# A change to a kernel

A Trainium2 kernel in Tile. Each change is traced through the code before it is run; then its result is given, and at the end why.

## The inputs

From the reference program:

~~~python
D_MODEL = 2048
BATCH = 1
SEQ = 512
DEPTH = 1
N_META = 16
CONV_K = 4
GDN_HEADS = 8
GDN_DK = 128
GDN_DV = 128
GDN_CHUNK = 64
GLA_HEADS = 4
GLA_DK = 128
GLA_DV = 256
GLA_CHUNK = 16
GLA_GATE_RANK = 16
GLA_GATE_NORMALIZER = 16.0
GDN_QK = GDN_HEADS * GDN_DK
GDN_V = GDN_HEADS * GDN_DV
GLA_QK = GLA_HEADS * GLA_DK
GLA_V = GLA_HEADS * GLA_DV
MIX_WIDTH = GDN_V + GLA_V
D_FF = -(-8 * D_MODEL // (3 * 256)) * 256
IN_SPLITS = (2 * GDN_QK + GDN_V, GDN_V, GDN_HEADS, GDN_HEADS, GLA_QK, GLA_QK, GLA_V, GLA_V, GLA_GATE_RANK)
D_IN = sum(IN_SPLITS)
IN_OFFSETS = tuple(int(i) for i in np.cumsum(IN_SPLITS)[:-1])
NORM_EPS = 1e-6
kernel_name = "hybrid_gdn_gla_meta_block"
_first_inputs = setup_inputs
_narrow_inputs = setup_inputs
~~~

The reference program's inputs, by name, type and shape:

~~~text
x: float32 [1, 512, 2048]
meta_tokens: float32 [16, 2048]
attn_norm_w: float32 [1, 2048]
w_in: float32 [1, 2048, 7200]
gdn_conv_w: float32 [1, 4, 3072]
gdn_a_log: float32 [1, 8]
gdn_dt_bias: float32 [1, 8]
gdn_norm_w: float32 [1, 128]
gla_gate_w2: float32 [1, 16, 512]
gla_gate_b: float32 [1, 512]
gla_norm_w: float32 [1, 256]
w_out: float32 [1, 2048, 2048]
ffn_norm_w: float32 [1, 2048]
w_gate: float32 [1, 2048, 5632]
w_up: float32 [1, 2048, 5632]
w_down: float32 [1, 5632, 2048]
final_norm_w: float32 [2048]
~~~

## The kernel

This version passes the check below. Parts that the changes do not touch are left out, as marked.

~~~python
import math
from contextlib import ExitStack
import concourse.bass as bass
import concourse.tile as tile
from concourse import mybir
from concourse.masks import make_identity
from concourse._compat import with_exitstack
F32 = mybir.dt.float32
F32R = mybir.dt.float32r
I32 = mybir.dt.int32
AF = mybir.ActivationFunctionType
ALU = mybir.AluOpType
AX = mybir.AxisListType.X
PSUM = bass.MemoryType.PSUM
DRAM = bass.MemoryType.DRAM
P = 128
D = 2048
KT = D // P
NM = 16
T = 512
NT = T // P
L = NM + T
HL = L // 2
DFF = 5632
EPS = 1e-6
GH, DK = 8, 128
LH = 4
O_Q, O_K, O_V, O_Z, O_A = 0, 1024, 2048, 3072, 4096
O_LQ, O_LK, O_LV, O_LR, O_LO = 4112, 4624, 5136, 6160, 7184
NCH = 5
AR = 21
TB = 11
RAW = 2
WB = 3
DMA_NS = (500, 3500)
SEM_NS = 140
WARM = 9
ORDER = "q0 k0 a0 v0 q1 k1 v1 q2 k2 v2 q3 k3 v3 Q0 V0 V1 Q1 V2 V3 z0 z1 z2 z3 R0 R1 R2 R3"
ZC = 1
EAGER = 1
LATE = 3
SPARE = 2
LIM = 6500
SP_CONV = 2
SP_GLA = 2
SQ = 1
SG = 1
INV = 2
PTB = 8
UB = 3
N2S = 22
KBLK = (12, 12, 10, 6, 4)
CS = [NM] + [P] * 4
CO = [0] + [NM + P * i for i in range(4)]
class Clock:
    now = 0.0
    last = None
    dma = 0.0
    chain = 0.0
class Paced:
    def __init__(self, eng, clock, fixed, rate):
        self.eng, self.clock, self.fixed, self.rate = eng, clock, fixed, rate
        self.end = 0.0
    def __getattr__(self, name):
        f, ck = getattr(self.eng, name), self.clock
        def issue(*args, **kw):
            out = kw.get("out", args[0] if args else None)
            if name == "dma_start":
                ck.dma = max(ck.dma + DMA_NS[0], ck.chain + DMA_NS[1])
            elif self.rate is None:
                n = math.prod(out.shape[1:])
                if name == "transpose":
                    cost = max(n / 2.4 + 13, 109)
                elif kw["rhs"].dtype == F32R:
                    cost = max(n / 2.4 + 13, 109)
                else:
                    cost = 2 * max(n / 1.2 + 4, 111)
                ck.now += cost
                ck.chain = max(ck.chain, ck.now) + SEM_NS
            elif hasattr(out, "shape"):
                hop = SEM_NS - 60 if ck.last is not self else 0
                ck.last = self
                self.end = max(self.end, ck.now, ck.chain + hop) + self.fixed + math.prod(out.shape[1:]) / self.rate
                ck.chain = self.end + 60
            return f(*args, **kw)
        return issue
@with_exitstack
def tile_block(
    ctx: ExitStack, tc: tile.TileContext,
    x, meta, attn_w, w_in, conv_w, a_log, dt_bias, gdn_w, w2, gate_b, gla_w,
    w_out, ffn_w, w_gate, w_up, w_down, final_w, out,
):
    nc = tc.nc
    clock = Clock()
    V, A, G, PE, SP = (Paced(*a) for a in (
        (nc.vector, clock, 157, 0.96), (nc.scalar, clock, 210, 1.2), (nc.gpsimd, clock, 200, 0.5),
        (nc.tensor, clock, 0, None), (nc.sync, clock, 0, 1.0)))
    mm = PE.matmul
    LN_EXP = "natural_log_exp_and_others"
    def pool(stack, name, **kw):
        return stack.enter_context(tc.tile_pool(name=name, bufs=kw.pop("bufs", 1), **kw))
    const = pool(ctx, "const")
    wp = pool(ctx, "wp")
    psD = pool(ctx, "psD", bufs=4, space=PSUM)
    psM = pool(ctx, "psM", bufs=4, space=PSUM)
    dram = pool(ctx, "dram", bufs=2, space=DRAM)
    sMx, sAr, sNB, sNA = ExitStack(), ExitStack(), ExitStack(), ExitStack()
    mx = pool(sMx, "mx")
    ar = pool(sAr, "ar", bufs=AR)
    npB = pool(sNB, "npB")
    npA = pool(sNA, "npA", side="right")
    def pd(name):
        return psD.tile([P, 512], F32, name=name, tag="d")
    def pm(name):
        return psM.tile([P, 512], F32, name=name, tag="m")
    live, promised = [0], [0]
    def ta(name, w=L):
        live[0] += 1
        return ar.tile([P, 536], F32, name=name, tag="a")[:, 0:w]
    def tb(name, dt=F32):
        return mx.tile([P, 2, P], dt, name=name, tag="b", bufs=TB)
    def two(ap):
        return ap.rearrange("p (h c) -> p h c", h=2)
    def flat(ap):
        return ap.rearrange("p a b -> p (a b)")
    tasks = []
    lim = [LIM]
    def tick():
        for t in list(tasks):
            if max(V.end, A.end) > clock.now + lim[0]:
                break
            if t[1] <= clock.now:
                step(t)
        clock.chain = clock.now
    def step(t):
        clock.chain = clock.now
        clock.dma = 0.0
        t[1] = math.inf
        try:
            t[1] = (next(t[0]) or 0) + max(clock.chain, clock.dma)
        except StopIteration:
            tasks.remove(t)
    def spawn(gen):
        tasks.append([gen, 0])
    def drain():
        while tasks:
            clock.now += 500
            tick()
    def need(ok):
        stop = clock.now + 1e6
        while not ok():
            assert clock.now < stop
            clock.now += 200
            tick()
    hooks = []
    flags = set()
    def until(f):
        while f not in flags:
            yield
    def free(n):
        live[0] -= n
    def room(n, spare):
        while live[0] + n > AR - spare:
            yield
    def room_now(n):
        promised[0] -= n
        need(lambda: live[0] + n <= AR)
    held = {}
    def acquire(tag, n=1):
        while held.get(tag, 0) >= n:
            yield
        held[tag] = held.get(tag, 0) + 1
    def release(tag):
        held[tag] -= 1
    granules = []
    state = {"dma": 0, "split": 0}
    def grow(i):
        while len(granules) <= i and jobs:
            next_job()
    def fetch(i, eng=A):
        grow(i)
        while state["dma"] <= min(i, len(granules) - 1):
            g = granules[state["dma"]]
            pl, tag, n = g.get("place", (None, "raw", RAW))
            g["raw"] = (pl or wp).tile([P, g["kk"], g["cols"]], F32, name="raw", tag=tag, bufs=n)
            for ap, c in g["loads"]:
                eng.dma_start(out=g["raw"][:, :, c:c + ap.shape[-1]], in_=ap)
            state["dma"] += 1
    def split(i):
        grow(i)
        while state["split"] <= min(i, len(granules) - 1):
            fetch(state["split"])
            g = granules[state["split"]]
            state["split"] += 1
            raw = g.pop("raw")
            if "split" in g:
                g["w"] = g["split"](raw)
                continue
            last_split()
            h = wp.tile([P, g["kk"], g["cols"]], F32R, name="wh", tag="wh", bufs=WB)
            l = wp.tile([P, g["kk"], g["cols"]], F32R, name="wl", tag="wl", bufs=WB)
            A.copy(out=h, in_=raw)
            V.tensor_tensor(out=l, in0=raw, in1=h.bitcast(F32), op=ALU.subtract)
            g["w"] = (h, l)
    def run_granules(a, b):
        for i in range(a, b):
            g = granules[i]
            split(i + WB - 2)
            fetch(i + WB + RAW - 2)
            for n, u in enumerate(g["units"]):
                u(*g["w"])
                clock.chain = clock.now
                if n == (5 if hooks else 0):
                    split(i + WB - 1)
                if hooks:
                    hooks.pop(0)()
                else:
                    tick()
            split(i + WB - 1)
            g.pop("w", None)
            if g["after"]:
                g["after"]()
    A.preload_act_table_set(LN_EXP)
    ident = const.tile([P, P], F32, name="ident")
    make_identity(nc, ident)
    onesR = const.tile([P, P], F32R, name="onesR")
    ones = onesR.bitcast(F32)
    one_c = const.tile([P, 1], F32, name="one_c")
    V.memset(one_c, 1.0)
    V.tensor_copy(out=onesR, in_=one_c.to_broadcast([P, P]))
    eps_c = const.tile([P, 1], F32, name="eps_c")
    V.memset(eps_c, EPS)
    eps_q = const.tile([P, 1], F32, name="eps_q")
    V.memset(eps_q, EPS * DK)
    colA = const.tile([P, P], F32, name="colA")
    colB = const.tile([P, 8], F32, name="colB")
    rowsA, rowsB = flat(tb("rowsA"))[:, 0:P], tb("rowsB")
    rowsB = flat(rowsB)[:, 0:P]
    mt = [mx.tile([P, 4, 2, P], F32, name="nt", tag="nt", bufs=2).rearrange("p a b c -> p (a b c)") for _ in range(2)]
# ... lines 240 to 247 left out
    tri = mx.tile([P, P], F32, name="tri")
    suR = mx.tile([P, P], F32R, name="suR")
    su = suR.bitcast(F32)
    hi64 = mx.tile([P, 1], F32, name="hi64")
    rowm = mx.tile([P, NCH], F32, name="rowm")
    bd32 = mx.tile([P, P], F32, name="bd32")
    lm = {s: mx.tile([P, 64], F32, name=f"lm{s}") for s in (1, 2, 4, 8, 16, 32, 64)}
    alog_b = mx.tile([P, GH], F32, name="alog_b")
    dtb_b = mx.tile([P, GH], F32, name="dtb_b")
    z64 = mx.tile([P, 2, P], F32, name="z64")
    z128 = mx.tile([P, 2, P], F32, name="z128")
    idd = dram.tile([33, 32], F32, name="idd", tag="idd", bufs=1)
    ntms = [mx.tile([32, 2, 32], F32, name=f"ntm{i}") for i in range(2)]
    GROUPS = [(slice(32 * g, 32 * g + 32), slice(0, 32)) for g in range(3)]
    GROUPS += [(slice(96 + 2 * g, 98 + 2 * g), slice(32, 34)) for g in range(3)]
    y0 = mx.tile([102, 11, 32], F32, name="y0")
    def t_consts():
# ... lines 265 to 275 left out
        def blocks(dst, step, w):
            n, m = dst.shape[1:]
            G.affine_select(out=dst, in_=ones[:, 0:n * m].rearrange("p (n m) -> p n m", m=m),
                            pattern=[[-step, n], [0, m]], compare_op=ALU.is_ge, fill=0.0, base=0, channel_multiplier=1)
            G.affine_select(out=dst, in_=dst, pattern=[[step, n], [0, m]], compare_op=ALU.is_ge, fill=0.0,
                            base=w - 1, channel_multiplier=-1)
# ... lines 282 to 301 left out
        V.tensor_copy(out=colB, in_=cps[:, 0:8])
        flags.add("consts")
    def rstd_of(dst, ssq, n):
        A.activation(out=dst, in_=ssq, func=AF.Ln, bias=eps_c[0:ssq.shape[0]], scale=1.0 / n)
        A.activation(out=dst, in_=dst, func=AF.Exp, scale=-0.5)
    def row_bcast(*jobs):
        for _, cols, dg in jobs:
            n, t = cols.shape
            V.tensor_tensor(out=dg[0:n, 0:t * n].rearrange("p (t n) -> p t n", n=n),
                            in0=ident[0:n, None, 0:n].to_broadcast([n, t, n]),
                            in1=cols.unsqueeze(2).to_broadcast([n, t, n]), op=ALU.mult)
        yield
        for dst, cols, dg in jobs:
            n, t = cols.shape
            ps = pm("rb")
            mm(out=ps[:, 0:t * n], lhsT=ones[0:n, :], rhs=dg[0:n, 0:t * n], start=True, stop=True)
            V.tensor_copy(out=dst, in_=ps[:, 0:t * n])
    nA = [npA.tile([P, 8, L], F32R, name=f"nA{i}") for i in range(2)]
    nB = [npB.tile([P, 8, L], F32R, name=f"nB{i}") for i in range(2)]
    def nk(k):
        return [(nA if k < 8 else nB)[i][:, k % 8, :] for i in range(2)]
    R1 = const.tile([P, L], F32, name="R1")
    xv = x.rearrange("b (t p) d -> p (b t) d", p=P)
    ssq = const.tile([P, NT, 4], F32, name="ssq")
    ssm4 = const.tile([NM, 4], F32, name="ssm4")
    ssm = const.tile([NM, 1], F32, name="ssm")
    rs4 = const.tile([P, NT], F32, name="rs4")
    xq = [[ta(f"x{g}_{t}", 512) for t in range(NT)] for g in range(4)]
    def load_x(g):
        for t in range(NT):
            SP.dma_start(out=xq[g][t], in_=xv[:, t, 512 * g:512 * g + 512])
    def n_meta():
        mps = pm("mps")
        for k in range(KT):
            PE.transpose(out=mps[:, NM * k:NM * k + NM], in_=mt[k // 8][0:NM, P * (k % 8):P * (k % 8) + P],
                         identity=ident[0:NM, 0:NM])
        mtmp = flat(tb("mtmp")).rearrange("p (k c) -> p k c", c=NM)
        V.tensor_tensor(out=mtmp, in0=mps[:, 0:256].rearrange("p (k c) -> p k c", c=NM),
                        in1=aw.unsqueeze(2).to_broadcast([P, KT, NM]), op=ALU.mult)
        for i, n in enumerate((nA, nB)):
            A.copy(out=n[0][:, :, 0:NM], in_=mtmp[:, 8 * i:8 * i + 8, :])
            V.tensor_tensor(out=n[1][:, :, 0:NM], in0=mtmp[:, 8 * i:8 * i + 8, :],
                            in1=n[0][:, :, 0:NM].bitcast(F32), op=ALU.subtract)
    n_done = [0]
    def n_tile(k):
        ps = pm("xT")
        for t in range(NT):
            PE.transpose(out=ps[:, P * t:P * t + P], in_=xq[k // 4][t][:, P * (k % 4):P * (k % 4) + P],
                         identity=ident)
        h, l = nk(k)
        A.activation(out=h[:, NM:L], in_=ps, func=AF.Copy, scale=aw[:, k:k + 1])
        V.scalar_tensor_tensor(out=l[:, NM:L], in0=ps, scalar=aw[:, k:k + 1], in1=h[:, NM:L].bitcast(F32),
                               op0=ALU.mult, op1=ALU.subtract)
        n_done[0] = k + 1
    def junk():
        return mx.tile([P, L], F32, name="sg1", tag="sg1", bufs=SG)[:, 0:512]
    def x_sq(g, t):
        A.activation(out=junk(), in_=xq[g][t], func=AF.Square, accum_out=ssq[:, t, g:g + 1])
    def m_sq(g):
        A.activation(out=junk()[0:NM], in_=mt[g // 2][0:NM, 512 * (g % 2):512 * (g % 2) + 512], func=AF.Square,
                     accum_out=ssm4[:, g:g + 1])
    def t_norm():
        V.tensor_reduce(out=rs4, in_=ssq, axis=AX, op=ALU.add)
        V.tensor_reduce(out=ssm, in_=ssm4, axis=AX, op=ALU.add)
        rstd_of(rs4, rs4, D)
        rstd_of(ssm, ssm, D)
        yield
        yield from row_bcast((R1[:, 0:NM], ssm, mx.tile([P, L], F32, name="dg", tag="sg1", bufs=SG)),
                             (R1[:, NM:L], rs4, mx.tile([P, L], F32, name="dg", tag="sq", bufs=SQ)))
        flags.add("R1")
    w_in_v = w_in[0].rearrange("(k p) c -> p k c", p=P)
    def job(loads, evac, full=True, cols=256, mw=P, kk=4, after=None, mid=None, begin=None, hv=None):
# ... lines 374 to 376 left out
        def unit(ct, k, i):
            def f(wh, wl):
# ... lines 379 to 389 left out
                if k == KT - 1:
                    need(lambda: "R1" in flags)
                    for hi, (a, b) in enumerate(hv):
                        evac(ct, bank[ct][hi][0:mw, 0:b - a], a, b)
# ... lines 394 to 399 left out
    def r1_evac(dst):
        def ev(ct, ps, a, b):
            V.tensor_tensor(out=dst[ct][:, a:b], in0=ps, in1=R1[0:ps.shape[0], a:b], op=ALU.mult)
        return ev
    tokc = mx.tile([P, NCH, 32], F32, name="tokc")
    gT = mx.tile([P, NCH, GH], F32, name="gT")
    gTH = mx.tile([P, NCH, GH], F32R, name="gTH")
    gTL = mx.tile([P, NCH, GH], F32R, name="gTL")
    bT = mx.tile([P, NCH, GH], F32, name="bT")
    t1 = mx.tile([P, NCH, GH], F32, name="t1")
    t2 = mx.tile([P, NCH, GH], F32, name="t2")
    nea = mx.tile([P, GH], F32, name="nea")
    exg = mx.tile([P, 3, NCH, GH], F32, name="exg")
    neg_egc = mx.tile([P, NCH, GH], F32, name="neg_egc")
    abT = mx.tile([64, L], F32, name="abT")
    def ab_job():
        hv = [(0, HL), (HL, L)]
        bank = []
        def split_ab(raw):
            w = wp.tile([P, 8, 64], F32R, name="wab", tag="wh", bufs=WB)
            A.copy(out=w[:, :, 0:32], in_=raw)
            V.tensor_tensor(out=w[:, :, 32:64], in0=raw, in1=w[:, :, 0:32].bitcast(F32), op=ALU.subtract)
            return (w,)
        def unit(k):
            def f(w):
                if k == 0:
                    bank.extend(pd("dn") for _ in hv)
                n_h, n_l = nk(k)
                for rows, mov, first in ((32, n_l, False), (64, n_h, False)) if k else ((64, n_h, True), (32, n_l, False)):
                    for ps, (a, b) in zip(bank, hv):
                        mm(out=ps[0:rows, 0:HL], lhsT=w[:, k % 8, 0:rows], rhs=mov[:, a:b], start=first,
                           stop=(k == KT - 1 and rows == 64))
                if k == KT - 1:
                    for ps, (a, b) in zip(bank, hv):
                        V.tensor_tensor(out=abT[:, a:b], in0=ps[0:64, 0:HL], in1=R1[0:64, a:b], op=ALU.mult)
                    spawn(t_ab())
            return f
# ... lines 437 to 440 left out
    def t_ab():
# ... lines 442 to 473 left out
        V.tensor_scalar(out=neg_egc, in0=exg[:, 0], scalar1=-1.0, scalar2=None, op0=ALU.mult)
        flags.add("ab")
    OM = [None] * 16
    mixd = dram.tile([KT, P, T], F32, name="mixd", tag="mixd", bufs=1)
    def t_silu(t, w):
        yield from acquire("sg1", SG)
        sg = mx.tile([P, L], F32, name="sg1", tag="sg1", bufs=SG)[:, 0:w]
# ... lines 481 to 491 left out
    def squares(t, w):
        sH = mx.tile([P, L], F32R, name="sqH", tag="sqH", bufs=SQ)[:, 0:w]
        sL = mx.tile([P, L], F32R, name="sqL", tag="sqL", bufs=SQ)[:, 0:w]
        sq = mx.tile([P, L], F32, name="sq", tag="sq", bufs=SQ)[:, 0:w]
        A.activation(out=sq, in_=t, func=AF.Square)
        A.copy(out=sH, in_=sq)
        yield
        V.tensor_tensor(out=sL, in0=sq, in1=sH.bitcast(F32), op=ALU.subtract)
        return sq, (sH, sL)
    pres = {}
    def gdn_job(j, gi):
        def begin():
            room_now(2)
            pres[j, gi] = [ta("pre", L + 3) for _ in range(2)]
            for p_ in pres[j, gi]:
                G.memset(p_[:, 0:3], 0.0)
        def ev(ct, ps, a, b):
            V.tensor_tensor(out=pres[j, gi][ct][:, 3 + a:3 + b], in0=ps, in1=R1[:, a:b], op=ALU.mult)
        hv = ((NM - 4, 270), (270, L)) if gi == 0 else None
        job([((O_Q, O_K, O_V)[gi] + 256 * j, 256, 0)], ev, begin=begin, hv=hv,
            after=lambda: flags.add(("pre", j, gi)))
    def t_conv(j, gi, h, res):
        t = 8 * gi + 2 * j + h
# ... lines 515 to 529 left out
        if gi < 2:
# ... lines 531 to 547 left out
            release("sq")
        flags.add(("conv", j, gi, h))
    def blk(ap, odd):
        return ap.rearrange("p h (a b c) -> p h a b c", a=2, b=2)[:, :, :, odd, :]
    def t_pair(j):
# ... lines 553 to 557 left out
        for gi in range(2):
            for h in range(2):
                yield from until(("conv", j, gi, h))
        flags.add(("qk", j))
        yield from until("ab")
        dn = dram.tile([38, 32, 32], F32, name="dn", tag="dn")
        dy = dram.tile([34, 33, 32], F32, name="dy", tag="dy")
        yield from acquire("nt", 2)
        nt = mx.tile([P, 4, 2, P], F32, name="nt", tag="nt", bufs=2)
        ntm = ntms[j % 2]
        PTs = []
        def decays(c):
            n = CS[c]
            g2 = []
            for gx in (gTH, gTL):
                t = tb("g2", F32R)
                G.tensor_tensor(out=t[0:n, :, 0:n], in0=tri[0:n, None, 0:n].to_broadcast([n, 2, n]),
                                in1=gx[0:n, c, hs:hs + 2].bitcast(F32).unsqueeze(2).to_broadcast([n, 2, n]),
                                op=ALU.mult)
                g2.append(t)
            return g2
        g2 = decays(0)
        yield
        for c in range(NCH):
# ... lines 582 to 613 left out
            if c > 0:
                pt = mx.tile([P, 2, P], F32, name="pt", tag="pt", bufs=PTB)
# ... lines 616 to 623 left out
            yield
        flags.add(("decays", j))
        for b in range(4):
            SP.dma_start(out=dn[8 * b:8 * b + 8].rearrange("x s c -> s x c"),
                         in_=nt[32 * b:32 * b + 32, :, :, 32 * b:32 * b + 32].rearrange("p c h x -> p (c h) x"))
        yield from acquire("inv")
        bl = mx.tile([102, 32, 32], F32, name="bl", tag="bl")
        y = mx.tile([102, 11, 32], F32, name="y", tag="y")
        tmp = mx.tile([102, 128], F32, name="tmp", tag="tmp")
# ... lines 633 to 645 left out
        yield
        flags.add(("inv", j))
        if j > 0:
            yield from until(("scan", j - 1))
# ... lines 650 to 652 left out
        yc = mx.tile([P, 8, 32], F32, name="yc", tag="yc")
        xc = mx.tile([P, 8, 32], F32, name="xc", tag="xc")
        ym = mx.tile([32, 2, 32], F32, name="ym", tag="ym")
# ... lines 656 to 661 left out
        S = mx.tile([P, 2, P], F32, name="S", tag="S")
        ready = {}
        def prepare(c):
            n, o = CS[c], CO[c]
            if c > 0:
                i = c - 1
                yx = mx.tile([P, 2, 320], F32, name="yx", tag="yx", bufs=2)
# ... lines 669 to 709 left out
        def scan(c):
            n, o = CS[c], CO[c]
            kt, vt, ys = ready.pop(c)
            r = vt
            if c > 0:
# ... lines 715 to 748 left out
        def t_prepare():
            for h in range(2):
                yield from until(("conv", j, 2, h))
            for c in range(NCH):
                if c > 1:
                    yield from until(("scanned", j, c - 2))
                yield from prepare(c)
                yield
                if c == NCH - 1:
                    free(2)
                flags.add(("prepared", j, c))
        spawn(t_prepare())
        for c in range(NCH):
            yield from until(("prepared", j, c))
            yield from scan(c)
            flags.add(("scanned", j, c))
            if c > 0:
                release("pt")
            yield
        flags.add(("scan", j))
        free(2)
        OM[hs:hs + 2] = [t[:, NM:L] for t in q]
# ... lines 771 to 774 left out
    def t_norm_o(tiles):
        ps = None
        for i, t in enumerate(tiles):
            yield from acquire("sq", SQ)
            rs, pair = yield from squares(t, T)
            yield
            if i == 0:
                ps = pm("on")
            for pi, sq in enumerate(pair):
                mm(out=ps, lhsT=onesR, rhs=sq, start=(i == 0 and pi == 0), stop=(i == len(tiles) - 1 and pi == 1))
            if i < len(tiles) - 1:
                release("sq")
        rstd_of(rs, ps, P * len(tiles))
        yield
        for t in tiles:
            V.tensor_tensor(out=t, in0=t, in1=rs, op=ALU.mult)
        release("sq")
        yield
    zss = {}
    def gate_job(base, j, **kw):
        def begin():
            room_now(2)
            zss[base, j] = [ta("zt", T) for _ in range(2)]
        def ev(ct, ps, a, b):
            V.tensor_tensor(out=zss[base, j][ct], in0=ps, in1=R1[:, a:b], op=ALU.mult)
        kw.setdefault("after", lambda: flags.add(("z", base, j)))
        job([((O_Z if base == 0 else O_LR) + 256 * j, 256, 0)], ev, full=False, begin=begin, **kw)
    def t_gate(base, j):
        yield from until(("z", base, j))
        zs = zss.pop((base, j))
        for z in zs:
            yield from t_silu(z, T)
        for i in range(2):
            om = OM[base + 2 * j + i]
            V.scalar_tensor_tensor(out=om, in0=om, scalar=gdnw if base == 0 else colB[:, 1 + i:2 + i], in1=zs[i],
                                   op0=ALU.mult, op1=ALU.mult)
            SP.dma_start(out=mixd[base + 2 * j + i], in_=om)
            yield
        free(4)
        flags.add(("mix", base, j))
    lqk, lvs = {}, {}
    def gla_qk_job(j):
        def beginq():
            room_now(4)
            lqk[j] = [ta("lq", T) for _ in range(2)], [ta("lk") for _ in range(2)]
        def evq(ct, ps, a, b):
            V.scalar_tensor_tensor(out=lqk[j][0][ct], in0=ps, scalar=float(DK) ** -0.5, in1=R1[:, a:b],
                                   op0=ALU.mult, op1=ALU.mult)
        def evk(ct, ps, a, b):
            V.tensor_tensor(out=lqk[j][1][ct][:, a:b], in0=ps, in1=R1[:, a:b], op=ALU.mult)
        job([(O_LQ + 256 * j, 256, 0)], evq, full=False, begin=beginq)
        job([(O_LK + 256 * j, 256, 0)], evk, after=lambda: flags.add(("lk", j)))
    def gla_v_job(h):
        def begin():
            room_now(2)
            lvs[h] = [ta("lv") for _ in range(2)]
        def ev(ct, ps, a, b):
            V.tensor_tensor(out=lvs[h][ct][:, a:b], in0=ps, in1=R1[:, a:b], op=ALU.mult)
        job([(O_LV + 256 * h, 256, 0)], ev, begin=begin, after=lambda: flags.add(("lv", h)))
    def t_gla(h):
        yield from until(("lk", h // 2))
        if h > 0:
            yield from until(("levels", h - 1))
        q, k = (t[h % 2] for t in lqk[h // 2])
        gb = colB[:, 3 + h:4 + h]
        w2h = flat(tb("w2h"))[0:48, 0:DK]
        V.memset(w2h, 0.0)
        for o in (0, 32):
            SP.dma_start(out=w2h[o:o + NM], in_=w2[0, :, DK * h:DK * h + DK])
        yield
        yield from room(4, SP_GLA)
        F, Gx = ta("F"), ta("Gx")
        e = ta("le")
        G.memset(Gx, 0.0)
        for a, b in ((0, HL), (HL, L)):
            ps = pm("lg")
            mm(out=ps[:, 0:HL], lhsT=w2h, rhs=abT[0:48, a:b], start=True, stop=True)
            A.activation(out=e[:, a:b], in_=ps[:, 0:HL], func=AF.Abs, bias=gb)
            V.tensor_scalar(out=F[:, a:b], in0=ps[:, 0:HL], scalar1=gb, scalar2=0.0, op0=ALU.add, op1=ALU.min)
            yield
        A.activation(out=e, in_=e, func=AF.Exp, scale=-1.0)
        A.activation(out=e, in_=e, func=AF.Ln, bias=one_c)
        yield
        V.tensor_tensor(out=F, in0=F, in1=e, op=ALU.subtract)
        free(1)
        sc = ta("sc", T)
        scv = sc.rearrange("p (c x) -> p c x", x=P)
        kx = k[:, NM:L]
        ps = pm("sc")
        for c in range(4):
            mm(out=ps[:, P * c:P * c + P], lhsT=kx[:, P * c:P * c + P], rhs=q[:, P * c:P * c + P],
               start=True, stop=True)
        V.tensor_tensor(out=scv, in0=ps.rearrange("p (c x) -> p c x", x=P),
                        in1=ident[:, None, :].to_broadcast([P, 4, P]), op=ALU.mult)
        yield from acquire("nt", 2)
        kst = mx.tile([P, 4, 2, P], F32, name="nt", tag="nt", bufs=2).rearrange("p a b c -> p (a b c)")
        kss = [kst[:, 0:T], kst[:, T:2 * T]]
        G.memset(kst, 0.0)
        s = 1
        while s <= 64:
            lo = 0 if s <= 8 else NM
            bv = lambda ap, s=s: ap.rearrange("p (n two s) -> p n two s", two=2, s=s)
            cv = lambda ap, s=s: ap.rearrange("p (n s) -> p n s", s=s)
            Fx, Gxx = bv(F[:, NM:L]), bv(Gx[:, NM:L])
            ks = kss[0]
            kss = kss[::-1]
            qe, ke = flat(tb("qe")), flat(tb("ke")) if s > 1 else None
            A.activation(out=cv(qe), in_=Fx[:, :, 1, :], func=AF.Exp, scale=1.0 / 16.0)
            if s > 1:
                A.activation(out=cv(ke), in_=Gxx[:, :, 0, :], func=AF.Exp, scale=1.0 / 16.0)
            V.tensor_tensor(out=cv(qe), in0=bv(q)[:, :, 1, :], in1=cv(qe), op=ALU.mult)
            if s > 1:
                V.tensor_tensor(out=bv(ks)[:, :, 0, :], in0=bv(kx)[:, :, 0, :], in1=cv(ke), op=ALU.mult)
            scored = clock.chain
            Fa, Ga = bv(F[:, lo:L]), bv(Gx[:, lo:L])
            nb = (L - lo) // (2 * s)
            G.tensor_tensor(out=Ga[:, :, 0, :], in0=Ga[:, :, 0, :],
                            in1=Fa[:, :, 1, s - 1:s].to_broadcast([P, nb, s]), op=ALU.add)
            G.tensor_tensor(out=Fa[:, :, 1, :], in0=Fa[:, :, 1, :],
                            in1=Fa[:, :, 0, s - 1:s].to_broadcast([P, nb, s]), op=ALU.add)
            summed, clock.chain = clock.chain, scored
            yield
            ps = pm("sc")
            for c in range(4):
                mm(out=ps[:, 64 * c:64 * c + 64], lhsT=(kx if s == 1 else ks)[:, P * c:P * c + P],
                   rhs=qe[:, 64 * c:64 * c + 64], start=True, stop=True)
            V.copy_predicated(scv.rearrange("p c (n two s) -> p c n two s", two=2, s=s)[:, :, :, 1, :],
                              cv(lm[s])[:, None, :, :].to_broadcast([P, 4, 64 // s, s]).bitcast(I32),
                              ps[:, 0:256].rearrange("p (c n s) -> p c n s", c=4, s=s))
            s *= 2
            clock.chain = max(clock.now, summed)
            yield
        tot = mx.tile([P, 4], F32, name="tot", tag="tot", bufs=2)
        A.activation(out=tot, in_=F[:, NM + P - 1:L:P], func=AF.Exp, scale=1.0 / 16.0)
        A.activation(out=Gx, in_=Gx, func=AF.Exp, scale=1.0 / 16.0)
        A.activation(out=F[:, NM:L], in_=F[:, NM:L], func=AF.Exp, scale=1.0 / 16.0)
        V.tensor_tensor(out=k, in0=k, in1=Gx, op=ALU.mult)
        V.tensor_tensor(out=q, in0=q, in1=F[:, NM:L], op=ALU.mult)
        yield
        release("nt")
        free(2)
        flags.add(("levels", h))
        yield from until(("lv", h))
        v = lvs.pop(h)
        om = q, k[:, NM:L]
        OM[8 + 2 * h], OM[9 + 2 * h] = om
        tok = {}
        def by_token(c):
            n, o = CS[c], CO[c]
            pt = pm("lT")
            for i, t in enumerate((k, v[0], v[1])):
                PE.transpose(out=pt[0:n, P * i:P * i + P], in_=t[:, o:o + n], identity=ident)
            kt, vf = flat(tb("lkt")), flat(tb("lvt"))
            A.copy(out=kt[0:n, 0:P], in_=pt[0:n, 0:P])
            A.copy(out=vf[0:n], in_=pt[0:n, P:3 * P])
            tok[c] = kt, vf
        S = flat(tb("lS"))
        by_token(0)
        yield
        for c in range(NCH):
            n, o = CS[c], CO[c]
            kt, vf = tok.pop(c)
            if c > 0:
                po = pm("lo")
                for i in range(2):
                    mm(out=po[:, P * i:P * i + P], lhsT=S[:, P * i:P * i + P], rhs=q[:, o - NM:o - NM + P],
                       start=True, stop=False)
                    mm(out=po[:, P * i:P * i + P], lhsT=vf[:, P * i:P * i + P], rhs=sc[:, o - NM:o - NM + P],
                       start=False, stop=True)
            if c < NCH - 1:
                pu = pm("lu")
                mm(out=pu[:, 0:256], lhsT=kt[0:n, 0:P], rhs=vf[0:n], start=True, stop=True)
                if c == 0:
                    V.tensor_copy(out=S, in_=pu[:, 0:256])
                else:
                    V.scalar_tensor_tensor(out=S, in0=S, scalar=tot[:, c - 1:c], in1=pu[:, 0:256],
                                           op0=ALU.mult, op1=ALU.add)
                by_token(c + 1)
            if c > 0:
                for i in range(2):
                    A.copy(out=om[i][:, o - NM:o - NM + P], in_=po[:, P * i:P * i + P])
            yield
        free(3)
        yield from t_norm_o(om)
        spawn(t_gate(8, h))
    sMA, sH, sMB = ExitStack(), ExitStack(), ExitStack()
    mH, mL = [None] * KT, [None] * KT
    def mix_tile(k, pl, stage):
        h, l = (pl.tile([P, T], F32R, name=f"m{q}{k}") for q in "HL")
        SP.dma_start(out=stage, in_=mixd[k])
        def f():
            A.copy(out=h, in_=stage)
            V.tensor_tensor(out=l, in0=stage, in1=h.bitcast(F32), op=ALU.subtract)
            mH[k], mL[k] = h, l
        return f
    def mix_tiles(ks, pl, stage, done):
        pend = []
        ks = list(ks)
        while ks or pend:
            while ks and len(pend) < 3:
                k = ks.pop(0)
                pend.append((mix_tile(k, pl, stage()), clock.now + DMA_NS[1]))
                clock.dma = 0.0
            f, t = pend.pop(0)
            while clock.now < t:
                yield
            f()
            done()
            yield
    def low_done():
        sNA.close()
        mixA = hbox["mixA"] = pool(sMA, "mixA", side="right")
        def stage():
            return ta("mst", T)
        def t_mixA():
            yield from room(3, 0)
            yield from mix_tiles(range(8), mixA, stage, lambda: free(1))
        spawn(t_mixA())
    jobs = ORDER.split()
    tiles = dict(q=2, k=2, v=2, a=0, Q=4, V=2, z=2, R=2)
    def next_job():
        gates = [o for o in jobs if o[0] in "zR"]
        ready = [o for o in gates if (("scanned", int(o[1]), ZC) if o[0] == "z" else ("levels", int(o[1]))) in flags]
        others = [o for o in jobs if o[0] not in "zR"]
        if ready and len(ready) >= (EAGER if len(others) > LATE else 9):
            o = ready[0]
        elif others and (not ready or live[0] + promised[0] + tiles[others[0][0]] <= AR - SPARE):
            o = others[0]
        else:
            o = (ready or gates)[0]
        jobs.remove(o)
        promised[0] += tiles[o[0]]
        j = int(o[1])
        if o[0] in "qkv":
            gdn_job(j, "qkv".index(o[0]))
        elif o[0] == "a":
            ab_job()
        elif o[0] == "Q":
            gla_qk_job(j)
        elif o[0] == "V":
            gla_v_job(j)
        else:
            gate_job(0 if o[0] == "z" else 8, j, **(dict() if jobs else dict(mid=low_done)))
        if not jobs:
            state["in"] = len(granules)
            granules.extend(rest)
    w_out_v = w_out[0].rearrange("(k p) c -> p k c", p=P)
    hbox = {}
    def tok_major(banks, wv, kbase, ktot, cb, pairs, done, new, used=lambda k: None):
        for g in range(ktot // 2):
            def unit(t, i, g=g):
                def f(wh, wl):
                    k = 2 * g + i
                    if k == 0:
                        banks[t] = new()
                    ts = slice(P * t, P * t + P)
                    need(lambda: pairs(k))
                    hi, lo = pairs(k)
                    for pi, (lhs, mov) in enumerate(((hi, wh), (lo, wh), (hi, wl))):
                        mm(out=banks[t], lhsT=lhs[:, ts], rhs=mov[:, i, :],
                           start=(k == 0 and pi == 0), stop=(k == ktot - 1 and pi == 2))
                    if t == NT - 1:
                        used(k)
                    if k == ktot - 1:
                        done(t, cb, banks[t])
                return f
            granules.append(dict(
                loads=[(wv[:, kbase + 2 * g:kbase + 2 * g + 2, 512 * cb:512 * cb + 512], 0)], kk=2, cols=512,
                units=[unit(t, i) for t in range(NT) for i in range(2)], after=None))
    places = []
    def place():
        pl, tag = places.pop(0)
        return pl.tile([P, T], F32R, name="pl", tag=tag), (pl, tag)
    def t_places(n):
        while len(places) < n:
            yield
    def wo_used(k):
        places.extend([(mix_pool(k), f"m{q}{k}") for q in "HL"])
    ssh = const.tile([P, NT, 4], F32, name="ssh")
    s1c = const.tile([P, NT], F32, name="s1c")
    r2c = const.tile([P, NT], F32, name="r2c")
    R2 = R1[:, 0:T]
    hd = dram.tile([P, NT, D], F32, name="hd", tag="hd", bufs=1)
    def junk2():
        return hbox["st"].tile([P, T], F32, name="jk", tag="jk", bufs=3)
    def wo_done(t, cb, ps):
        need(lambda: ("h", cb) in flags)
        hv = hbox["h"][cb][t]
        V.tensor_tensor(out=hv, in0=hv, in1=ps, op=ALU.add)
        A.activation(out=junk2(), in_=hv, func=AF.Square, accum_out=ssh[:, t, cb:cb + 1])
    def t_h(cb):
        h = hbox["h"][cb] = [hbox["hq"].tile([P, T], F32, name="h", tag=f"h{cb % 2}{t}") for t in range(NT)]
        for t in range(NT):
            A.dma_start(out=h[t], in_=xv[:, t, T * cb:T * cb + T])
            if t % 2:
                yield
        flags.add(("h", cb))
    B = [None] * (KT // 2)
    def t_scale():
        s = s1c
        rstd_of(s, ssh[:, :, 0], T)
        dg = hbox["dg"] = hbox["up"].tile([P, NT, P], F32, name="dgs", tag="dgs")
        V.tensor_tensor(out=dg, in0=ident[:, None, :].to_broadcast([P, NT, P]),
                        in1=s.unsqueeze(2).to_broadcast([P, NT, P]), op=ALU.mult)
        yield
    def norm_steps():
        V.tensor_reduce(out=r2c, in_=ssh, axis=AX, op=ALU.add)
        V.reciprocal(out=s1c, in_=s1c)
        rstd_of(r2c, r2c, D)
        yield
        dg = junk2()
        V.tensor_tensor(out=r2c, in0=r2c, in1=s1c, op=ALU.mult)
        V.tensor_tensor(out=dg.rearrange("p (t n) -> p t n", n=P), in0=ident[:, None, :].to_broadcast([P, NT, P]),
                        in1=r2c.unsqueeze(2).to_broadcast([P, NT, P]), op=ALU.mult)
        ps = pm("rb")
        mm(out=ps, lhsT=ones, rhs=dg, start=True, stop=True)
        yield
        V.tensor_copy(out=R2, in_=ps)
        flags.add("R2")
        yield
    def t_n2(cb):
        h = hbox["h"][cb]
        yield from acquire("n2")
        yield
        if cb == 0:
            yield from t_scale()
        for j in (2 * cb, 2 * cb + 1):
            bt = hbox["up"].tile([P, 4, 256], F32, name="bt", tag="t4", bufs=2)
            for i in range(2):
                k = 2 * j + i
                ps = pm("hT")
                c = 128 * (k % 4)
                for t in range(NT):
                    mm(out=ps[:, P * t:P * t + P], lhsT=h[t][:, c:c + P], rhs=hbox["dg"][:, t, :], start=True, stop=True)
                A.activation(out=bt[:, 2 * i:2 * i + 2, :], in_=ps, func=AF.Copy, scale=fw[:, k:k + 1])
            b12, b11, b22, b21 = (bt[:, i, :] for i in range(4))
            if j == KT // 2 - 2:
                norm = norm_steps()
                next(norm)
            elif j == KT // 2 - 1:
                next(norm)
                flags.add("hT")
            yield
            if j == KT // 2 - 1:
                next(norm)
            rt = hbox["up"].tile([P, 4, 256], F32, name="rt", tag="t4", bufs=2)
            q, r1, r2, r3 = (rt[:, i, :] for i in range(4))
            yield from t_places(7)
            pl = [place() for _ in range(7)]
            tiles_ = dict(zip(("b11", "b21", "b22", "q", "r1", "r2", "r3"), zip(pl, (b11, b21, b22, q, r1, r2, r3))))
            def high(*names):
                for n in names:
                    (p_, _), src = tiles_[n]
                    A.copy(out=p_[:, 0:256], in_=src)
            def low(*names):
                for n in names:
                    (p_, _), src = tiles_[n]
                    V.tensor_tensor(out=p_[:, 256:512], in0=src, in1=p_[:, 0:256].bitcast(F32), op=ALU.subtract)
            high("b11", "b21", "b22")
            V.tensor_tensor(out=r1, in0=b11, in1=b12, op=ALU.subtract)
            V.scalar_tensor_tensor(out=r3, in0=b22, scalar=-1.0, in1=b12, op0=ALU.mult, op1=ALU.subtract)
            V.tensor_tensor(out=r2, in0=b22, in1=r1, op=ALU.subtract)
            high("r1", "r3", "r2")
            low("b11")
            V.tensor_tensor(out=q, in0=b21, in1=r2, op=ALU.subtract)
            high("q")
            low("b21", "b22", "r1", "r3", "r2", "q")
            clock.chain = max(V.end, A.end)
            yield
            B[j] = pl
        for t in range(NT):
            SP.dma_start(out=hd[:, t, T * cb:T * cb + T], in_=h[t])
        if cb >= 2:
            places.extend((hbox["hq"], f"h{cb % 2}{t}") for t in range(NT))
        release("n2")
        if cb < 2:
            yield from t_h(cb + 2)
    for cb in range(4):
        tok_major({}, w_out_v, 0, KT, cb, lambda k: mH[k] and (mH[k], mL[k]), wo_done, lambda: pd("wo"),
                  wo_used if cb == 3 else lambda k: None)
    n_wo = len(granules)
    w_gate_v = w_gate[0].rearrange("(k p) c -> p k c", p=P)
    w_up_v = w_up[0].rearrange("(k p) c -> p k c", p=P)
    w_dn_v = w_down[0].rearrange("(k p) c -> p k c", p=P)
    KD = DFF // P
    NU = DFF // 128
    actd = dram.tile([KD, P, T], F32, name="actd", tag="actd", bufs=1)
    late = []
    def between():
        clock.chain = clock.now
        if late:
            late.pop(0)()
            clock.chain = clock.now
    def last_split():
        f = hbox.pop("split", None)
        if f:
            f()
    def split_up(raw):
        r = raw.rearrange("p (j q) (m c) -> p j (q m) c", q=2, m=2)
        a21, a11, a22, a12 = (r[:, :, i, :] for i in range(4))
        up = hbox["up"]
        ah = up.tile([P, 2, 3, P], F32R, name="ah", tag="ah", bufs=UB)
        al = up.tile([P, 2, 3, P], F32R, name="al", tag="al", bufs=UB)
        sh = wp.tile([P, 2, 4, P], F32R, name="sh", tag="wh", bufs=WB)
        sl = wp.tile([P, 2, 4, P], F32R, name="sl", tag="wl", bufs=WB)
        s = up.tile([P, 2, 4, P], F32, name="us", tag="us", bufs=2)
# ... lines 1181 to 1193 left out
        def low():
            V.tensor_tensor(out=al, in0=r[:, :, 1:4, :], in1=ah.bitcast(F32), op=ALU.subtract)
            clock.chain = clock.now
            V.tensor_tensor(out=sl, in0=s, in1=sh.bitcast(F32), op=ALU.subtract)
# ... lines 1198 to 1200 left out
    PRODUCTS = (((5, 5), (2, 1)), ((3, 6), (4, 4)), ((1, 3), (6, 2)), ((0, 0),))
    sgs = {}
    def up_block(n):
        banks = []
        wv, c0 = (w_gate_v, w_up_v)[n % 2], 256 * (n // 2)
        def evac():
            def two_(ps):
                return ps.rearrange("p (a b) -> p a b", a=2)
            if n % 2 == 0:
                need(lambda: "R2" in flags)
                sgs[0] = hbox["up"].tile([P, 4, 256], F32, name="sg", tag="t4", bufs=2)
            cu = sgs[0] if n % 2 == 0 else hbox["up"].tile([P, 4, 256], F32, name="up", tag="t4", bufs=2)
            p1 = hbox["up"].tile([P, 1, 256], F32, name="p1", tag="p1")
# ... lines 1214 to 1224 left out
            if n % 2 == 0:
                V.tensor_tensor(out=cu, in0=cu, in1=R2.unsqueeze(1).to_broadcast([P, 2, T]), op=ALU.mult)
                A.activation(out=cu, in_=cu, func=AF.Silu)
                if n == NU - 2:
# ... lines 1229 to 1233 left out
        def at_end():
            steps = evac()
            late.extend([lambda: next(steps)] * 5)
        for g in range(4):
            def unit(i, b, g=g):
                def f(w):
                    j = 2 * g + i
                    if j == 0:
                        if n == 1 and b == 0:
                            need(lambda: "hT" in flags)
                        banks.append((pd if n % 2 == 0 else pm)("ub"))
                    need(lambda: B[j])
# ... lines 1246 to 1264 left out
    ssf = const.tile([P, NT, 4], F32, name="ssf")
    rf = const.tile([P, NT], F32, name="rf")
# ... lines 1267 to 1269 left out
    def dn_done(t, cb, ps):
        need(lambda: ("hf", cb) in flags)
        hv = hbox["hf"][:, t, 512 * cb:512 * cb + 512]
        V.scalar_tensor_tensor(out=hv, in0=ps, scalar=r2c[:, t:t + 1], in1=hv, op0=ALU.mult, op1=ALU.add)
    def dn_last(t, cb, ps):
# ... lines 1275 to 1283 left out
        if cb == 3:
            for c, eng in ((0, V), (1, A), (2, V), (3, A)):
                hv = h[:, t, 512 * c:512 * c + 512]
                if eng is V:
                    V.tensor_scalar(out=hv, in0=hv, scalar1=r, scalar2=None, op0=ALU.mult)
                else:
                    A.activation(out=hv, in_=hv, func=AF.Copy, scale=r)
                SP.dma_start(out=ov[:, t, 512 * c:512 * c + 512], in_=hv)
    def t_stream(what):
        pend = []
        what = list(what)
        def load(eng):
            src, dst, key = what.pop(0)
            raw = junk2()
            eng.dma_start(out=raw, in_=src)
            pend.append((raw, dst, key, clock.now + DMA_NS[1]))
            clock.dma = 0.0
        for _ in range(3):
            load(SP)
        yield from until("up")
        while what or pend:
            while what and len(pend) < 3:
                load(A)
            raw, dst, key, t = pend.pop(0)
            while clock.now < t:
                yield
# ... lines 1310 to 1316 left out
    LK = kb[-2]
    for k0, k1 in zip(kb[:-2], kb[1:-1]):
        def used(k, k0=k0):
            places.extend(acts[k0 + k][2:])
        for cb in range(4):
            tok_major({}, w_dn_v, k0, k1 - k0, cb, lambda k, k0=k0: (k0 + k in acts) and acts[k0 + k][0:2], dn_done,
                      lambda: pd("dwn"), used if cb == 3 else lambda k: None)
    def run_last():
        for t in range(NT):
            ts = slice(P * t, P * t + P)
            for cb in range(4):
                ps = pm("dwn")
                for k in range(LK, KD):
                    wh, wl = lw[k, cb][0:2]
                    hi, lo = acts[k][0:2]
                    for pi, (lhs, mov) in enumerate(((hi, wh), (lo, wh), (hi, wl))):
                        mm(out=ps, lhsT=lhs[:, ts], rhs=mov, start=(k == LK and pi == 0),
                           stop=(k == KD - 1 and pi == 2))
                dn_last(t, cb, ps)
    rest = granules[:]
    granules.clear()
    with tc.manual_schedule():
# ... lines 1339 to 1345 left out
        ones_w = mx.tile([P, L], F32R, name="ones_w", tag="sqH", bufs=SQ)[:, 0:512]
# ... lines 1347 to 1361 left out
        for k in range(4, KT):
            hooks.append(lambda k=k: n_tile(k))
            hooks.append(lambda n=2 if k < 12 else 1: [squares_left.pop(0)() for _ in range(n) if squares_left])
        def start():
            while squares_left:
                squares_left.pop(0)()
            free(16)
            for t in [t_norm(), t_consts()] + [t_pair(j) for j in range(4)]:
                spawn(t)
            tick()
# ... lines 1372 to 1394 left out
        def t_mixB():
            yield from mix_tiles(range(8, KT), mixB, junk2, lambda: None)
            yield from t_h(0)
            yield 5000
            yield from t_h(1)
# ... lines 1400 to 1409 left out
        run_granules(n_in + n_up - 4, n_in + n_up - 2)
        flags.add("up")
        run_granules(n_in + n_up - 2, n_in + n_up)
        while late:
            late.pop(0)()
        sU.close()
        lim[0] = LIM
        dp = pool(sH, "dp")
        h = hbox["hf"] = dp.tile([P, NT, D], F32, name="hf")
        fwb = hbox["fwb"] = dp.tile([P, D], F32, name="fwb")
        def load_h(cb, eng):
            for t in range(NT):
                eng.dma_start(out=h[:, t, 512 * cb:512 * cb + 512], in_=hd[:, t, 512 * cb:512 * cb + 512])
            flags.add(("hf", cb))
        def t_hf():
            load_h(0, SP)
            while len(acts) < KBLK[0]:
                yield
            for cb in range(1, 4):
                load_h(cb, A)
                yield 5000
            A.dma_start(out=fwb, in_=final_w.partition_broadcast(P))
# ... lines 1432 to 1437 left out
_INS = ['x', 'meta_tokens', 'attn_norm_w', 'w_in', 'gdn_conv_w', 'gdn_a_log', 'gdn_dt_bias', 'gdn_norm_w',
        'gla_gate_w2', 'gla_gate_b', 'gla_norm_w', 'w_out', 'ffn_norm_w', 'w_gate', 'w_up', 'w_down',
        'final_norm_w']
_OUTS = [((1, T, D), 'float32')]
def kernel(**inputs):
# ... lines 1443 to 1449 left out
    for name in _INS:
        a = _np.ascontiguousarray(inputs[name])
        arrays[f"in_{name}_dram"] = a
        args.append(nc.dram_tensor(f"in_{name}_dram", a.shape, _mybir.dt.from_np(a.dtype), kind="ExternalInput").ap())
    for i, (shape, dtype) in enumerate(_OUTS):
        dt = _mybir.dt.from_np(_np.dtype(dtype))
        args.append(nc.dram_tensor(f"out_{i}_dram", shape, dt, kind="ExternalOutput").ap())
# ... lines 1457 to 1462 left out
~~~

## The check

Each version is built for the chip and then run in the instruction-level simulator with its race detector on. The run must end, and the outputs must be finite and agree with the reference within bounds. A version can fail by a data race, a semaphore race, a deadlock, NaN or inf, wrong values, a read of memory that it has not written, or a refusal by the build. The simulator fills memory that was never written with NaN and refuses most reads of bytes that still belong to an earlier tile. Tile gives a tile its slot at its first write; tiles of one tag take their slots in the order in which the code first writes them, while other ready work may be reordered; a deadlock over slots is found when the kernel is built.

## Change 1, to the kernel above

~~~diff
--- before.py
+++ after.py
@@ -35,7 +35,7 @@
 DMA_NS = (500, 3500)
 SEM_NS = 140
 WARM = 9
-ORDER = "q0 k0 a0 v0 q1 k1 v1 q2 k2 v2 q3 k3 v3 Q0 V0 V1 Q1 V2 V3 z0 z1 z2 z3 R0 R1 R2 R3"
+ORDER = "q0 k0 a0 v0 q1 k1 v1 Q0 V0 q2 k2 v2 V1 q3 k3 v3 Q1 V2 V3 z0 z1 z2 z3 R0 R1 R2 R3"
 ZC = 1
 EAGER = 1
 LATE = 3
@@ -972,9 +972,15 @@
         ks = list(ks)
         while ks or pend:
             while ks and len(pend) < 3:
-                k = ks.pop(0)
+                k = next((k for k in ks if ("mix", k // 8 * 8, k % 8 // 2) in flags), None)
+                if k is None:
+                    break
+                ks.remove(k)
                 pend.append((mix_tile(k, pl, stage()), clock.now + DMA_NS[1]))
                 clock.dma = 0.0
+            if not pend:
+                yield
+                continue
             f, t = pend.pop(0)
             while clock.now < t:
                 yield
~~~

### Trace

1. Hunk 1 rewrites `ORDER`: Q0 and V0 move before q2, V1 before q3. This touches the `ar` slots (tag "a", AR=21) and the overlap of `t_gla` with `t_pair` on tags "nt", "b" and "sq". Hunk 2 changes which `k` `mix_tiles` takes next, gated on `("mix", base, j)` flags, with a `break` and an idle `yield`. It touches `mixd`, the stage tiles ("mst" in tag "a", or "jk") and `mH`/`mL`.

2. Are the strings complete? Old and new both hold q,k,v 0..3, a0, Q0, Q1, V0..V3, z0..3 and R0..3, so 27 jobs each. The order q,k,v per pair is kept, and a0 is still third.

3. Does the flag key match its writer? `t_gate(base, j)` writes `mixd[base + 2 * j + i]` for i=0,1, then does `flags.add(("mix", base, j))`. For k=0 the key is ("mix",0,0); k=5 gives ("mix",0,2); k=7 gives ("mix",0,3); k=8 gives ("mix",8,0); k=15 gives ("mix",8,3). All match, and the flag follows both stores in program order. The read of `mixd[k]` is therefore traced after its write, and Tile adds the wait on the store's completion. The DRAM access is closed.

4. Does the key lookup spin? With nothing ready and `pend` empty the generator yields None. `step` sets its time to about `clock.now`, and `tick` walks a list copy, so each tick runs it once. With `pend` non-empty, `break` goes on to pop one entry. `pend.pop(0)` never meets an empty list, because `if not pend` precedes it. Last trip: `ks` empty and `pend` drained, the loop ends.

5. Out-of-order k: `pl.tile` is named `f"m{q}{k}"`, one tile per name, and f stores `mH[k], mL[k]`. `need(lambda: pairs(k))` polls per k. `wo_used` later uses the same tags by k. Order does not matter.

6. Can the mix wait for itself? Flags for k 0..7 come from `t_gate(0, j)`, which needs the z jobs and `OM`, nothing from `mixA`. For k 8..15 `t_mixB` needs `t_gate(8, h)`, again independent. No cycle appears.

7. Stage room: `room(3, 0)` is tested once. While idle, up to 3 counted slots vanish and another task may take them. After `low_done` the last gate job has already passed `begin`. The remaining printed taker is `t_gla`: `room(4, SP_GLA)` enters at live at most 15, then holds F, Gx and e (3; sc replaces e), giving 18. Three stages then give 21 = AR. It fits exactly.

8. Early Q0: `t_gla(0)` reads `abT` with no `until("ab")`. `ab_job` writes `abT` at k == KT-1, third in the list; the flag ("lk",0) comes after the ninth job's evacuation. It also reads `colB` and `lm`, written in `t_consts`, which is spawned in `start()` ahead of the pairs; seven jobs stand before Q0. Its body is partly left out. Program order holds.

9. Slot count by hand: q0,k0,v0 6; q1,k1,v1 12; Q0 16; V0 18; q2 20; k2 would be 22, so `room_now` ticks until live is at most 19. Pair 0 then finishes: `free(2)` in `t_prepare` and `free(2)` after the scan leave 16. k2 makes 18. z0 becomes ready at ("scanned",0,1); it takes 2 and its gate frees 4. The stream moves on. Does a conv of pair 0 wait for room? Several long jobs have passed since its inputs; t_conv is partly left out.

10. Could GLA starve? `t_gla(0)` needs live at most 15. Q0, V0, V1, Q1, V2, V3 hold 16 if all were loaded before it started. The old order reaches the same 16. In the new order Q0 arrives while pairs drain, and each gate gives back 4, so a count at or below 15 comes up before Q1, V2 and V3 are placed. `need` would assert otherwise; this depends on the modelled clock and cannot be closed by hand.

11. Tag "nt": both users call `acquire("nt", 2)`. GLA's holder waits only on its own yields up to `release("nt")`, so it always releases. The pair's release is in left-out lines. "sq" in `t_norm_o` is released per tile. Tag "b" has no counter: GLA holds lS, two token tiles and two next ones (5), decays hold 2 to 4, and prepare and scan are partly left out. GLA already overlapped the late pairs before, so the mix of holders is not new in kind, though it recurs more often.

12. Last job: `mid=low_done` is passed only if a gate is last. V3 stays the last non-gate; R3 needs levels 3, which follow a chain of four level loops, so V3 is long placed by then.

13. Weighing: no data hazard follows from printed lines. The riskiest new access is the out-of-order read of `mixd[k]`, closed by the flag added after both stores. What remains is a slot deadlock in "a" or "b" from the earlier Q0/V0, possible but not shown. The forecast is a pass, with D the nearest alternative.

Verdict before the run: it passes the check (chance of passing: 72 in 100).

### Result

The version passed the check. It also gave the right result on a Trainium2 chip.

## Why change 1 passed

A near version produced NaN or inf:

~~~text
NonfiniteError: mixd_162 has 65536 nan elements, 100%
~~~

From that version to this one:

~~~diff
--- before.py
+++ after.py
@@ -973,7 +973,13 @@
         while ks or pend:
             while ks and len(pend) < 3:
-                k = ks.pop(0)
+                k = next((k for k in ks if ("mix", k // 8 * 8, k % 8 // 2) in flags), None)
+                if k is None:
+                    break
+                ks.remove(k)
                 pend.append((mix_tile(k, pl, stage()), clock.now + DMA_NS[1]))
                 clock.dma = 0.0
+            if not pend:
+                yield
+                continue
             f, t = pend.pop(0)
             while clock.now < t:
~~~

The easiest place to break was the load of `mixd[k]` in `mix_tile`: `SP.dma_start(out=stage, in_=mixd[k])`. Tile derives a dependency from accesses in the order the code issues them. A load issued before `SP.dma_start(out=mixd[base + 2 * j + i], in_=om)` therefore has no earlier write to wait on; the later store can only be held behind the read.

The generators run by a modelled clock, so nothing else in the printed lines makes gate j finish before `mix_tiles` starts. The near version took `k = ks.pop(0)` whatever had been stored. Its message reports `mixd_162` with 65536 nan elements, 100%. One slab `[P, T]` is 128 × 512 = 65536, so the read that failed covered one whole slab, before any write to it. Which `k` it was, and whether the `mixA` or `mixB` stream read it, is not printed.

The passing version picks only a `k` whose `("mix", k // 8 * 8, k % 8 // 2)` is in `flags`. `t_gate` adds that flag after both stores are issued, so the load always follows its store in program order and Tile adds the wait. `if not pend: yield; continue` keeps the empty case from reaching `pend.pop(0)`. With the old `ORDER`, only the timing of the gates against the stream can have kept the unguarded pop safe for the `mixA` stream; the lines that start `mixB` are partly left out.

The trace in hindsight. The forecast was right. Step 3 decided it: it matched the key to the flag and placed the flag after both stores; steps 4 and 5 closed the empty list and the changed order. The near run confirms that this guard is needed. Step 12 is false in "R3 needs levels 3": with no other jobs left, `o = (ready or gates)[0]` takes R3 without that flag. Its "so V3 is long placed" also does not follow, since `("levels", 3)` is added before `until(("lv", h))`. Step 11 says of "nt" "both users call acquire": `mt` also takes two "nt" tiles, without it in the printed lines. The result settles the open slot doubts of steps 9 to 11 for this build only; those steps leaned on `t_conv`, `prepare` and `scan`, partly left out, and step 11's earlier overlap was a guess.

To carry over. When a job order changes in a kernel whose generators are interleaved by a modelled clock, check that each read of a DRAM slab that the kernel itself stores is issued after the store of the same slab, as here by gating it on a flag added after that store, because Tile orders only what the code has already issued.
